# A change to a kernel

A Trainium2 kernel in Tile for eight cores. Each change is traced through the code before it is run; then its result is given, and at the end why.

## The inputs

From the reference program:

~~~python
D_MODEL = 2048
BATCH = 1
SEQ = 512
DEPTH = 1
DEC_BATCH = 1
DEC_SEQ = 256
PAST_LEN = 128
ATTN_HEADS = 16
ATTN_HEAD_DIM = 128
ATTN_WIDTH = ATTN_HEADS * ATTN_HEAD_DIM
DILATED_PATTERNS = ((128, 1), (512, 4), (2048, 16))
N_BUCKETS = 32
BUCKET_MAX_DIST = 1024
SSM_HEADS = 32
SSM_HEAD_DIM = 64
SSM_WIDTH = SSM_HEADS * SSM_HEAD_DIM
SSM_GROUPS = 4
SSM_HEADS_PER_GROUP = SSM_HEADS // SSM_GROUPS
SSM_STATE = 128
CONV_WIDTH = 5
CHUNK = 128
CONV_CH = SSM_WIDTH + 2 * SSM_GROUPS * SSM_STATE
MIX_WIDTH = ATTN_WIDTH + SSM_WIDTH
IN_COLS = 4 * ATTN_WIDTH + SSM_WIDTH + CONV_CH + 2 * SSM_HEADS
EPS = 1e-6
kernel_name = "hybrid_dilated_attn_ssd_encoder"
_drawn_inputs = setup_float32
def setup_float32(seed: int = 0) -> dict:
    key = jax.random.key(0)
    ks = jax.random.split(key, 16)
    f32 = jnp.float32
    dt0 = jnp.exp(jax.random.uniform(ks[8], (DEPTH, SSM_HEADS), f32) * (math.log(0.1) - math.log(0.001))
                  + math.log(0.001))
    dt1 = jnp.exp(jax.random.uniform(ks[9], (DEPTH, SSM_HEADS), f32) * (math.log(0.1) - math.log(0.001))
                  + math.log(0.001))
    return {
        "x_prompt": jax.random.normal(ks[0], (BATCH, SEQ, D_MODEL), f32),
        "x_sample": jax.random.normal(ks[1], (DEC_BATCH, DEC_SEQ, D_MODEL), f32),
        "pre_norm_g": 1.0 + 0.1 * jax.random.normal(ks[2], (DEPTH, D_MODEL), f32),
        "w_in": jax.random.normal(ks[3], (DEPTH, D_MODEL, IN_COLS), f32) * D_MODEL ** -0.5,
        "rel_bias_table": 0.5 * jax.random.normal(ks[4], (N_BUCKETS, ATTN_HEADS), f32),
        "attn_norm_g": 1.0 + 0.1 * jax.random.normal(ks[5], (DEPTH, ATTN_WIDTH), f32),
        "conv_w": jax.random.normal(ks[6], (DEPTH, CONV_WIDTH, CONV_CH), f32) * CONV_WIDTH ** -0.5,
        "conv_b": 0.02 * jax.random.normal(ks[7], (DEPTH, CONV_CH), f32),
        "dt_bias_fwd": dt0 + jnp.log(-jnp.expm1(-dt0)),
        "dt_bias_bwd": dt1 + jnp.log(-jnp.expm1(-dt1)),
        "a_log_fwd": jnp.log(jax.random.uniform(ks[10], (DEPTH, SSM_HEADS), f32, 1.0, 16.0)),
        "a_log_bwd": jnp.log(jax.random.uniform(ks[11], (DEPTH, SSM_HEADS), f32, 1.0, 16.0)),
        "d_skip": 1.0 + 0.1 * jax.random.normal(ks[12], (DEPTH, SSM_HEADS), f32),
        "ssm_norm_g": 1.0 + 0.1 * jax.random.normal(ks[13], (DEPTH, SSM_WIDTH), f32),
        "w_out": jax.random.normal(ks[14], (DEPTH, MIX_WIDTH, D_MODEL), f32) * MIX_WIDTH ** -0.5,
        "post_norm_g": 1.0 + 0.1 * jax.random.normal(ks[15], (DEPTH, D_MODEL), f32),
    }
def setup_float32(seed=0):
    import zlib
    import numpy as np
    out = dict(_drawn_inputs(seed))
    spreads = {}
    factors = {'conv_b': 2.956}
    for name, (base, spread) in spreads.items():
        noise = np.random.default_rng([zlib.crc32(name.encode()), seed]).standard_normal(out[name].shape)
        drawn = base * np.exp(spread * noise) if base else spread * noise
        out[name] = __import__('jax').numpy.asarray(drawn.astype(out[name].dtype))
    for name, factor in factors.items():
        out[name] = (out[name] * factor).astype(out[name].dtype)
    return out
def setup_inputs():
    return {k: jnp.asarray(v).astype(jnp.bfloat16) for k, v in setup_float32(0).items()}
~~~

## The kernel

This version passes the check below. Parts that the changes do not touch are left out, as marked.

~~~python
import math
import numpy as np
import ml_dtypes
import concourse.bass as bass
from concourse import mybir
BF = mybir.dt.bfloat16
F32 = mybir.dt.float32
AF = mybir.ActivationFunctionType
OP = mybir.AluOpType
AX = mybir.AxisListType
G8 = [list(range(8))]
EPS = 1e-6
C8 = ("core_a", "core_b", "hbm")
def input_shard_spec():
    return {
        "rel_bias_table": (None, C8),
# ... lines 17 to 24 left out
        "post_norm_g": (None, C8),
# ... lines 26 to 32 left out
        / np.float32(math.log(1024 / max_exact)) * np.float32(nb - max_exact)
    ).astype(np.int32)
    large = np.minimum(large, nb - 1)
    return np.where(rel > 0, nb, 0) + np.where(n < max_exact, n, large)
def _consts():
    i = np.arange(128)
    u, l = i[:, None], i[None, :]
    mats = np.stack([u == l, u <= l, u >= l, u > l, u < l, np.ones((128, 128), bool)], 1)
    mats = mats.astype(np.float32).astype(ml_dtypes.bfloat16)
    d = np.arange(1024) - 511
    b = _bucket(d)
    onehot = (np.arange(32)[:, None] == b[None, :]).astype(np.float32).astype(ml_dtypes.bfloat16)
    a = np.abs(d)
    c = (a <= 64).astype(int) + ((a % 4 == 0) & (a <= 256)) + ((a % 16 == 0) & (a <= 1024))
    logc = np.where(c > 0, np.log(np.maximum(c, 1).astype(np.float64)), -1e30).astype(np.float32)
    return mats, onehot, np.ascontiguousarray(logc[None, :])
def kernel(tc, ins, outs):
    nc = tc.nc
    pid = nc.sync.partition_id()
    mats_np, onehot_np, logc_np = _consts()
    mats_d = nc.inline_tensor(mats_np, name="c_mats")
    onehot_d = nc.inline_tensor(onehot_np, name="c_onehot")
    logc_d = nc.inline_tensor(logc_np, name="c_logc")
    scr = nc.dram_tensor("bias_scr", [2, 128, 1024], F32)
    SC = 1.0 / math.sqrt(128.0)
    w_in = ins["w_in"]
    wsrc = w_in[0].rearrange("(k p) c -> p k c", p=128)
    xp, xs_in = ins["x_prompt"], ins["x_sample"]
    import contextlib
    with contextlib.ExitStack() as st:
        cp = st.enter_context(tc.sbuf_pool(name="const", bufs=1))
        wp = st.enter_context(tc.sbuf_pool(name="work", bufs=2))
        hp = st.enter_context(tc.sbuf_pool(name="hpool", bufs=1))
        pj = st.enter_context(tc.psum_pool(name="pj", bufs=3))
# ... lines 67 to 72 stand in the diff
        mats = cp.tile([128, 6, 128], BF, name="mats")
        nc.sync.dma_start(out=mats[:, 0, :], in_=mats_d[:, 0, :])
        ident = mats[:, 0, :]
        prow = cp.tile([16, 128], BF, name="prow")
        nc.scalar.dma_start(out=prow[:], in_=ins["pre_norm_g"][0].rearrange("(k p) -> k p", p=128))
        mhalf = cp.tile([128, 16], F32, name="mhalf")
        nc.gpsimd.memset(mhalf[:], -0.5)
        def load_w(name, off, n, eng=None):
            t = cp.tile([128, 16, 264], BF, name=name, tag="w256", bufs=3)[:, :, 0:256] if n == 256 else cp.tile([128, 16, n], BF, name=name)
            for h in range(2):
                nc.sync.dma_start(out=t[:, h * 8:(h + 1) * 8, :], in_=wsrc[:, h * 8:(h + 1) * 8, bass.ds(off, n)])
            return t
        w_bc = cp.tile([128, 16, 128], BF, name="w_bc")
        w_xs = cp.tile([128, 16, 264], BF, name="w_xs", tag="w256", bufs=3)[:, :, 0:256]
        def load_bcxs(h):
            hs = slice(h * 8, h * 8 + 8)
            nc.sync.dma_start(out=w_bc[:, hs, :], in_=wsrc[:, hs, bass.ds(pid * 128 + 12288, 128)])
            nc.sync.dma_start(out=w_xs[:, hs, :], in_=wsrc[:, hs, bass.ds(pid * 256 + 10240, 256)])
        load_bcxs(0)
        x96n = cp.tile([128, 2048], BF, name="x96n", tag="b4b")[0:96, :]
        sq = x96n
        ss = cp.tile([96, 2], F32, name="ssx")
        nc.scalar.activation(sq[:, 0:1024], x96[:, 0:1024], AF.Square, accum_out=ss[:, 0:1])
        nc.vector.scalar_tensor_tensor(out=sq[:, 1024:2048], in0=x96[:, 1024:2048], scalar=1.0, in1=x96[:, 1024:2048],
                                       op0=OP.mult, op1=OP.mult, accum_out=ss[:, 1:2])
        rx = cp.tile([96, 2], F32, name="rx")
        nc.vector.tensor_tensor(out=rx[:, 0:1], in0=ss[:, 0:1], in1=ss[:, 1:2], op=OP.add)
        nc.vector.tensor_scalar(out=rx[:, 0:1], in0=rx[:, 0:1], scalar1=1.0 / 2048, scalar2=EPS, op0=OP.mult, op1=OP.add)
        nc.gpsimd.tensor_tensor(out=rx[:, 1:2], in0=rx[:, 0:1], in1=mhalf[0:96, 0:1], op=OP.pow)
        gpre = cp.tile([128, 16], BF, name="gpre")
        tpg = ptr.tile([128, 8, 128], BF, name="tp", tag="tp")
        nc.tensor.transpose(tpg[:, 0, 0:16], prow[:], ident[0:16, 0:16])
        nc.vector.tensor_copy(out=gpre[:], in_=tpg[:, 0, 0:16])
# ... lines 106 to 108 left out
        with tc.collective(replica_groups=G8, shared_outs=[t[:] for t in hTp + hTs], sems=4) as cc:
            incs = []
            for c in range(4):
                nc.vector.tensor_scalar(out=x96n[:, c * 512:(c + 1) * 512], in0=x96[:, c * 512:(c + 1) * 512],
                                        scalar1=rx[:, 1:2], scalar2=None, op0=OP.mult)
                tp = ptr.tile([128, 8, 128], BF, name="tp", tag="tp")
                for k in range(4):
                    kk = c * 4 + k
                    nc.tensor.transpose(tp[:, k, 0:96], x96n[:, kk * 128:(kk + 1) * 128], ident[0:96, 0:96])
                nc.vector.tensor_tensor(out=hloc[:, c * 4:c * 4 + 4, :], in0=tp[:, 0:4, 0:96],
                                        in1=gpre[:, c * 4:c * 4 + 4].unsqueeze(2).broadcast_to([128, 4, 96]), op=OP.mult)
                r = cc.sems[c]
                n = cc.remote_dma_broadcast_einops(hTp[c][:], hloc[:, c * 4:c * 4 + 4, 0:64], remote_sem=r,
                                                   repeat="R p k t -> S p k R t")
                n += cc.remote_dma_broadcast_einops(hTs[c][:], hloc[:, c * 4:c * 4 + 4, 64:96], remote_sem=r,
                                                    repeat="R p k t -> S p k R t")
                incs.append(n)
# ... lines 126 to 128 left out
            for c in range(4):
                cc.wait_inc(cc.sems[c], incs[c], acquire=[hTp[c][:], hTs[c][:]])
        w_zs = cp.tile([128, 16, 264], BF, name="w_zs", tag="w256", bufs=3)
        for h in range(2):
            nc.vector.tensor_copy(out=w_zs[0:1, h * 8:h * 8 + 1, 0:1], in_=hTs[1][0:1, 0, 0, 0:1])
        for h in range(2):
            nc.sync.dma_start(out=w_zs[:, h * 8:(h + 1) * 8, 0:256], in_=wsrc[:, h * 8:(h + 1) * 8, bass.ds(pid * 256 + 8192, 256)])
        nc.sync.dma_start(out=w_zs[:, :, 256:260], in_=wsrc[:, :, bass.ds(pid * 4 + 13312, 4)])
        nc.sync.dma_start(out=w_zs[:, :, 260:264], in_=wsrc[:, :, bass.ds(pid * 4 + 13344, 4)])
        nc.sync.dma_start(out=mats[:, 1:6, :], in_=mats_d[:, 1:6, :])
        qrow = cp.tile([22, 128], BF, name="qrow")
        cwsrc, cbsrc = ins["conv_w"], ins["conv_b"]
        for j, off in enumerate((pid * 256, pid * 256 + 128, pid * 128 + 2048)):
            nc.sync.dma_start(out=qrow[j * 6:j * 6 + 5, :], in_=cwsrc[0, :, bass.ds(off, 128)])
            nc.sync.dma_start(out=qrow[j * 6 + 5:j * 6 + 6, :], in_=cbsrc[:, bass.ds(off, 128)])
        nc.sync.dma_start(out=qrow[18:20, :], in_=ins["attn_norm_g"][0].rearrange("(k p) -> k p", p=128))
        nc.sync.dma_start(out=qrow[20:22, :], in_=ins["ssm_norm_g"][0].rearrange("(k p) -> k p", p=128))
        dtb = cp.tile([128, 8], BF, name="dtb")
        alog = cp.tile([128, 8], BF, name="alog")
        nc.sync.dma_start(out=dtb[:, 0:4], in_=ins["dt_bias_fwd"][0].partition_broadcast(128))
        nc.sync.dma_start(out=dtb[:, 4:8], in_=ins["dt_bias_bwd"][0].partition_broadcast(128))
        nc.sync.dma_start(out=alog[:, 0:4], in_=ins["a_log_fwd"][0].partition_broadcast(128))
        nc.sync.dma_start(out=alog[:, 4:8], in_=ins["a_log_bwd"][0].partition_broadcast(128))
        dsk = cp.tile([128, 4], BF, name="dsk")
        nc.sync.dma_start(out=dsk[:], in_=ins["d_skip"][0].partition_broadcast(128))
        def h_prompt(k):
            return hTp[k // 4][:, k % 4].rearrange("p r t -> p (r t)")
        def h_sample(k):
            return hTs[k // 4][:, k % 4].rearrange("p r t -> p (r t)")
        def h_tok(k, t):
            if t < 4:
                return h_prompt(k)[:, t * 128:(t + 1) * 128]
            return h_sample(k)[:, (t - 4) * 128:(t - 3) * 128]
        def proj_T(w, j):
            a = pj.tile([128, 512], F32, name="pa", tag="pj")
            b = pj.tile([128, 512], F32, name="pb", tag="pj")
            for k in range(16):
                nc.tensor.matmul(a[:], lhsT=w[:, k, j * 128:(j + 1) * 128], rhs=h_prompt(k), start=k == 0, stop=k == 15)
# ... lines 167 to 172 stand in the diff
            for i, (w, j) in enumerate(((w_bc, 0), (w_xs, 0), (w_xs, 1))):
                for k in range(4 * c, 4 * c + 4):
                    l = w[:, k, j * 128:(j + 1) * 128]
                    nc.tensor.matmul(pa[i][:], lhsT=l, rhs=h_prompt(k), start=k == 0, stop=k == 15)
                    nc.tensor.matmul(pb[i][:, 0:256], lhsT=l, rhs=h_sample(k), start=k == 0, stop=k == 15)
        tpq = ptr.tile([128, 8, 128], BF, name="tp", tag="tp")
        nc.tensor.transpose(tpq[:, 0, 0:22], qrow[:], ident[0:22, 0:22])
        cwf = cp.tile([128, 3, 6], F32, name="cwf")
        nc.vector.tensor_scalar(out=cwf[:].rearrange("p a b -> p (a b)"), in0=tpq[:, 0, 0:18], scalar1=0.5, scalar2=None, op0=OP.mult)
        gatt = cp.tile([128, 4], F32, name="gatt")
# ... lines 183 to 201 stand in the diff
                                               op0=OP.add, op1=OP.mult)
        bc_loc = cp.tile([128, 768], BF, name="bc_loc")
        conv_silu(pa[0], pb[0], 2, bc_loc)
        bc_all = cp.tile([128, 8, 768], BF, name="bc_all", tag="t12", bufs=2)
        with tc.collective(replica_groups=G8, shared_outs=[bc_all[:]], sems=1) as cc:
            (r,) = cc.sems
            n = cc.remote_dma_broadcast_einops(bc_all[:], bc_loc[:], remote_sem=r, repeat="R p t -> S p R t")
            cc.wait_inc(r, n, acquire=[bc_all[:]])
        BT = cp.tile([128, 768], BF, name="BT", tag="m0")
        CT = cp.tile([128, 768], BF, name="CT", tag="m1")
        grp = nc.sync.snap(pid // 2)
        nc.sync.dma_start(out=BT[:], in_=bc_all[:, bass.ds(grp, 1), :].rearrange("p a t -> p (a t)"))
        nc.sync.dma_start(out=CT[:], in_=bc_all[:, bass.ds(grp + 4, 1), :].rearrange("p a t -> p (a t)"))
# ... lines 215 to 221 stand in the diff
            conv_silu(pa[1 + j], pb[1 + j], j, xsT[j])
        dtr = cp.tile([128, 6, 8], F32, name="dtr")
        zg = cp.tile([128, 6, 256], BF, name="zg", tag="s1")
        for t in range(6):
            ps = pj.tile([128, 512], F32, name="pz", tag="pj")
# ... lines 227 to 234 stand in the diff
        dabs = cp.tile([128, 48], F32, name="dabs")
        dtrf = dtr[:].rearrange("p t h -> p (t h)")
        nc.scalar.activation(dabs[:], dtrf, AF.Abs)
        nc.scalar.activation(dabs[:], dabs[:], AF.Exp, scale=-1.0)
        ea = cp.tile([128, 8], F32, name="ea")
        nc.scalar.activation(ea[:], alog[:], AF.Exp)
        nc.scalar.activation(dabs[:], dabs[:], AF.Ln, bias=1.0)
        dt = cp.tile([128, 6, 8], F32, name="dt")
        dtf = dt[:].rearrange("p t h -> p (t h)")
        nc.vector.scalar_tensor_tensor(out=dtf, in0=dtrf, scalar=0.0, in1=dabs[:], op0=OP.max, op1=OP.add)
        adt = cp.tile([128, 2, 6, 4], F32, name="adt")
        for di in range(2):
            nc.vector.scalar_tensor_tensor(out=adt[:, di], in0=dt[:, :, di * 4:di * 4 + 4], scalar=-1.0,
                                           in1=ea[:, di * 4:di * 4 + 4].unsqueeze(1).broadcast_to([128, 6, 4]),
                                           op0=OP.mult, op1=OP.mult)
        mats32 = cp.tile([128, 6, 128], F32, name="mats32", tag="s2")
        nc.gpsimd.tensor_copy(out=mats32[:], in_=mats[:])
        psc = py.tile([128, 5, 24], F32, name="psc", tag="y")
        adf = adt[:, 0].rearrange("p t h -> p (t h)")
        adb = adt[:, 1].rearrange("p t h -> p (t h)")
        for i, (m, src) in enumerate(((1, adf), (3, adf), (2, adb), (4, adb))):
            nc.tensor.matmul(psc[:, i, :], lhsT=mats32[:, m, :], rhs=src, start=True, stop=True)
        psd = py.tile([128, 2, 24], F32, name="psd", tag="y")
        nc.tensor.matmul(psd[:].rearrange("p a b -> p (a b)"), lhsT=mats32[:, 5, :], rhs=adt[:].rearrange("p d t h -> p (d t h)"),
                         start=True, stop=True)
        eac = cp.tile([128, 4, 6, 4], F32, name="eac")
        nc.scalar.activation(eac[:].rearrange("p a t h -> p a (t h)"), psc[:, 0:4, :], AF.Exp)
        cd = cp.tile([128, 2, 6, 4], F32, name="cd")
        nc.scalar.activation(cd[:].rearrange("p a t h -> p a (t h)"), psd[:], AF.Exp)
        wst = cp.tile([128, 2, 6, 4], F32, name="wst")
        for di in range(2):
            nc.vector.tensor_tensor(out=wst[:, di], in0=dt[:, :, di * 4:di * 4 + 4], in1=eac[:, 1 + 2 * di], op=OP.mult)
        diagD = cp.tile([128, 2, 128], BF, name="diagD")
        for j in range(2):
            nc.vector.tensor_tensor(out=diagD[:, j, :].rearrange("p (h c) -> p h c", h=2), in0=ident.rearrange("p (h c) -> p h c", h=2),
                                    in1=dsk[:, 2 * j:2 * j + 2].unsqueeze(2).broadcast_to([128, 2, 64]), op=OP.mult)
        def bch(ap):
            return ap.unsqueeze(2).broadcast_to([128, 4, 64])
        def v4(ap):
            return ap.rearrange("p (h d) -> p h d", h=4)
        Bn = cp.tile([128, 6, 128], BF, name="Bn")
        xn = cp.tile([128, 6, 256], BF, name="xn")
        for t in range(6):
            tp = ptr.tile([128, 8, 128], BF, name="tp", tag="tp")
            nc.tensor.transpose(tp[:, 0, :], xsT[0][:, t * 128:(t + 1) * 128], ident)
            nc.tensor.transpose(tp[:, 1, :], xsT[1][:, t * 128:(t + 1) * 128], ident)
            nc.tensor.transpose(tp[:, 2, :], BT[:, t * 128:(t + 1) * 128], ident)
            nc.vector.tensor_copy(out=xn[:, t, :], in_=tp[:, 0:2, :].rearrange("p a b -> p (a b)"))
            nc.scalar.copy(Bn[:, t, :], tp[:, 2, :])
        prev = {}
        for di, seqs in ((0, ((0, 1, 2, 3), (4, 5))), (1, ((3, 2, 1, 0), (5, 4)))):
# ... lines 286 to 292 stand in the diff
                    pb16 = cp.tile([128, 256], BF, name=f"prev{di}_{b_}")
# ... lines 294 to 303 stand in the diff
                        cur = nxt
                    prev[(di, b_)] = pb16
# ... lines 306 to 329 stand in the diff
            ys = None
            for di in range(2):
# ... lines 332 to 338 stand in the diff
                    else:
                        nc.gpsimd.tensor_tensor(out=ys[:], in0=ys[:], in1=yo[:], op=OP.add)
            psy = py.tile([128, 256], F32, name="psy", tag="y")
            for h in range(4):
                o = psy[:, h * 64:(h + 1) * 64]
                nc.tensor.matmul(o, lhsT=xsT[h // 2][:, t * 128:(t + 1) * 128],
# ... lines 345 to 354 stand in the diff
            (r,) = cc.sems
            n = cc.remote_dma_broadcast_einops(sss_all[:], sss[:], remote_sem=r, repeat="R p t -> S p R t")
            cc.wait_inc(r, n, acquire=[sss_all[:]])
        spair = cp.tile([128, 2, 6], F32, name="spair")
        nc.sync.dma_start(out=spair[:], in_=sss_all[:, bass.ds(grp * 2, 2), :])
        rs = cp.tile([128, 2, 6], F32, name="rs")
        nc.vector.tensor_tensor(out=rs[:, 0], in0=spair[:, 0], in1=spair[:, 1], op=OP.add)
        nc.vector.tensor_scalar(out=rs[:, 0], in0=rs[:, 0], scalar1=1.0 / 512, scalar2=EPS, op0=OP.mult, op1=OP.add)
        nc.gpsimd.tensor_tensor(out=rs[:, 1], in0=rs[:, 0], in1=mhalf[:, 0:6], op=OP.pow)
# ... lines 364 to 370 stand in the diff
                nc.tensor.transpose(tp[:, j, :], yn[:, j * 128:(j + 1) * 128], ident)
# ... lines 372 to 401 stand in the diff
            a, b = proj_T(w_q, h)
            nc.scalar.activation(qT[:, h, 0:512], a[:], AF.Copy, scale=SC)
            nc.scalar.activation(qT[:, h, 512:768], b[:, 0:256], AF.Copy, scale=SC)
            a, b = proj_T(w_k, h)
            nc.scalar.copy(kT[:, h, 0:512], a[:])
# ... lines 407 to 433 stand in the diff
            nc.scalar.copy(vn[:, t, :], ps[:, 0:256])
# ... lines 435 to 452 stand in the diff
            po2 = pj.tile([128, 512], F32, name="po2", tag="pj")
            for jt in range(2):
                nc.tensor.matmul(po2[:, 0:256], lhsT=vn[:, 4 + jt, h * 128:(h + 1) * 128], rhs=PTs[h][:, jt, :], start=jt == 0, stop=jt == 1)
# ... lines 456 to 465 stand in the diff
                nc.tensor.matmul(psq[:, t:t + 1], lhsT=osq[h][:, t * 128:(t + 1) * 128], rhs=mats[:, 5, 0:1], start=h == 0, stop=h == 1)
# ... lines 467 to 473 stand in the diff
        ra = cp.tile([128, 2, 6], F32, name="ra")
        nc.vector.tensor_reduce(out=ra[:, 0], in_=sso_all[:].rearrange("p r t -> p t r"), axis=AX.X, op=OP.add)
        nc.vector.tensor_scalar(out=ra[:, 0], in0=ra[:, 0], scalar1=1.0 / 2048, scalar2=EPS, op0=OP.mult, op1=OP.add)
        nc.gpsimd.tensor_tensor(out=ra[:, 1], in0=ra[:, 0], in1=mhalf[:, 0:6], op=OP.pow)
        w_o = []
        for i in (1, 0):
            t_ = cp.tile([128, 16, 264], BF, name=f"w_o{i}", tag="w256", bufs=3)[:, :, 0:256]
# ... lines 481 to 533 stand in the diff
~~~

## The check

Each version is built for the chip and then run in the instruction-level simulator with its race detector on. The run must end, and the outputs must be finite and agree with the reference within bounds. A version can fail by a data race, a semaphore race, a deadlock, NaN or inf, wrong values, a read of memory that it has not written, or a refusal by the build. The simulator fills memory that was never written with NaN and refuses most reads of bytes that still belong to an earlier tile. Tile gives a tile its slot at its first write; tiles of one tag take their slots in the order in which the code first writes them, while other ready work may be reordered; a deadlock over slots is found when the kernel is built.

## Change 1, to the kernel above

~~~diff
--- before.py
+++ after.py
@@ -67,6 +67,8 @@
         ptr = st.enter_context(tc.psum_pool(name="ptr", bufs=2))
         pe_ = st.enter_context(tc.psum_pool(name="pe", bufs=2))
         py = st.enter_context(tc.psum_pool(name="py", bufs=1))
+        wps_stack = contextlib.ExitStack()
+        wps = wps_stack.enter_context(tc.sbuf_pool(name="ssmw", bufs=2))
         x96 = cp.tile([128, 2048], BF, name="x96", tag="b4a")[0:96, :]
         nc.sync.dma_start(out=x96[0:64, :], in_=xp[0, bass.ds(pid * 64, 64), :])
         nc.scalar.dma_start(out=x96[64:96, :], in_=xs_in[0, bass.ds(nc.scalar.partition_id() * 32, 32), :])
@@ -167,6 +169,23 @@
             for k in range(16):
                 nc.tensor.matmul(b[:, 0:256], lhsT=w[:, k, j * 128:(j + 1) * 128], rhs=h_sample(k), start=k == 0, stop=k == 15)
             return a, b
+        tab = cp.tile([32, 2], BF, name="tab")
+        nc.sync.dma_start(out=tab[:], in_=ins["rel_bias_table"][:, :])
+        oneh = cp.tile([32, 1024], BF, name="oneh")
+        nc.sync.dma_start(out=oneh[:], in_=onehot_d[:])
+        logc = cp.tile([128, 1024], F32, name="logc", tag="b4b")
+        nc.sync.dma_start(out=logc[:], in_=logc_d[0].partition_broadcast(128))
+        TB = cp.tile([128, 2, 896], F32, name="TB")
+        tabb = cp.tile([32, 2, 128], BF, name="tabb")
+        nc.vector.tensor_copy(out=tabb[:], in_=tab[:].unsqueeze(2).broadcast_to([32, 2, 128]))
+        for h in range(2):
+            bv = cp.tile([128, 1024], F32, name="bv", tag="b4a")
+            for i in range(2):
+                psv = ptr.tile([128, 512], F32, name="psv", tag="tp")
+                nc.tensor.matmul(psv[:], lhsT=tabb[:, h, :], rhs=oneh[:, i * 512:(i + 1) * 512], start=True, stop=True)
+                nc.vector.tensor_tensor(out=bv[:, i * 512:(i + 1) * 512], in0=psv[:], in1=logc[:, i * 512:(i + 1) * 512], op=OP.add)
+            nc.sync.dma_start(out=scr[h], in_=bv[:])
+            nc.sync.dma_start(out=TB[:, h, :], in_=bass.AP(scr, h * 128 * 1024 + 127, [[1023, 128], [1, 896]]))
         pa = [pj.tile([128, 512], F32, name="pa", tag="pj") for _ in range(3)]
         pb = [pe_.tile([128, 512], F32, name="pbe", tag="e") for _ in range(2)] + [py.tile([128, 256], F32, name="pby", tag="y")]
         for c in range(4):
@@ -183,19 +202,19 @@
         nc.vector.tensor_copy(out=gatt[:], in_=tpq[:, 0, 18:22])
         gssm = gatt[:, 2:4]
         def conv_silu(a, b, j, out):
-            u = wp.tile([128, 776], BF, name="u")
+            u = wps.tile([128, 776], BF, name="u")
             nc.gpsimd.memset(u[:, 0:2], 0.0)
             nc.gpsimd.memset(u[:, 514:518], 0.0)
             nc.gpsimd.memset(u[:, 774:776], 0.0)
             nc.scalar.copy(u[:, 2:514], a[:])
             nc.scalar.copy(u[:, 518:774], b[:, 0:256])
-            acc = wp.tile([128, 772], F32, name="acc", bufs=1)
+            acc = wps.tile([128, 772], F32, name="acc", bufs=1)
             nc.vector.tensor_scalar(out=acc[:], in0=u[:, 0:772], scalar1=cwf[:, j, 0:1], scalar2=cwf[:, j, 5:6],
                                     op0=OP.mult, op1=OP.add)
             for i in range(1, 5):
                 nc.vector.scalar_tensor_tensor(out=acc[:], in0=u[:, i:i + 772], scalar=cwf[:, j, i:i + 1], in1=acc[:],
                                                op0=OP.mult, op1=OP.add)
-            th = wp.tile([128, 772], F32, name="th", bufs=1)
+            th = wps.tile([128, 772], F32, name="th", bufs=1)
             nc.scalar.activation(th[:], acc[:], AF.Tanh)
             for o, i, n in ((0, 0, 512), (512, 516, 256)):
                 nc.vector.scalar_tensor_tensor(out=out[:, o:o + n], in0=th[:, i:i + n], scalar=1.0, in1=acc[:, i:i + n],
@@ -215,7 +234,6 @@
         w_q = load_w("w_q", pid * 256, 256)
         w_k = load_w("w_k", pid * 256 + 2048, 256)
         wosrc = ins["w_out"][0].rearrange("(k p) c -> p k c", p=128)
-        xres = cp.tile([128, 6, 256], BF, name="xres")
         gpost = cp.tile([128, 256], BF, name="gpost")
         xsT = [cp.tile([128, 768], BF, name=f"xsT{j}") for j in range(2)]
         for j in range(2):
@@ -227,8 +245,8 @@
             for k in range(16):
                 nc.tensor.matmul(ps[:, 0:264], lhsT=h_tok(k, t), rhs=w_zs[:, k, :], start=k == 0, stop=k == 15)
             nc.vector.tensor_tensor(out=dtr[:, t, :], in0=ps[:, 256:264], in1=dtb[:], op=OP.add)
-            zh = wp.tile([128, 256], F32, name="zh")
-            tz = wp.tile([128, 256], F32, name="tz")
+            zh = wps.tile([128, 256], F32, name="zh")
+            tz = wps.tile([128, 256], F32, name="tz")
             nc.scalar.activation(tz[:], ps[:, 0:256], AF.Tanh, scale=0.5)
             nc.scalar.activation(zh[:], ps[:, 0:256], AF.Copy, scale=0.5)
             nc.vector.scalar_tensor_tensor(out=zg[:, t, :], in0=tz[:], scalar=1.0, in1=zh[:], op0=OP.add, op1=OP.mult)
@@ -286,7 +304,7 @@
             for seq in seqs:
                 cur = None
                 for a_, b_ in zip(seq[:-1], seq[1:]):
-                    xw = wp.tile([128, 256], BF, name="xw")
+                    xw = wps.tile([128, 256], BF, name="xw")
                     nc.vector.tensor_tensor(out=v4(xw[:]), in0=v4(xn[:, a_, :]), in1=bch(wst[:, di, a_, :]), op=OP.mult)
                     pst = py.tile([128, 256], F32, name="pst", tag="y")
                     nc.tensor.matmul(pst[:], lhsT=Bn[:, a_, :], rhs=xw[:], start=True, stop=True)
@@ -294,10 +312,10 @@
                     if cur is None:
                         nc.scalar.copy(pb16[:], pst[:])
                         if len(seq) > 2:
-                            cur = wp.tile([128, 256], F32, name="cur", bufs=3)
+                            cur = wps.tile([128, 256], F32, name="cur", bufs=3)
                             nc.vector.tensor_copy(out=cur[:], in_=pst[:])
                     else:
-                        nxt = wp.tile([128, 256], F32, name="cur", bufs=3)
+                        nxt = wps.tile([128, 256], F32, name="cur", bufs=3)
                         nc.vector.tensor_tensor(out=v4(nxt[:]), in0=v4(cur[:]), in1=bch(cd[:, di, a_, :]), op=OP.mult)
                         nc.vector.tensor_tensor(out=nxt[:], in0=nxt[:], in1=pst[:], op=OP.add)
                         nc.scalar.copy(pb16[:], nxt[:])
@@ -306,24 +324,24 @@
         yg = cp.tile([128, 6, 256], BF, name="yg", tag="s3")
         sss = cp.tile([128, 6], F32, name="sss")
         for t in range(6):
-            V = [wp.tile([128, 4, 128], BF, name=f"V{d}") for d in range(2)]
+            V = [wps.tile([128, 4, 128], BF, name=f"V{d}") for d in range(2)]
             for di in range(2):
                 nc.gpsimd.tensor_tensor(out=V[di][:], in0=mats[:, 1 + di, :].unsqueeze(1).broadcast_to([128, 4, 128]),
                                         in1=adt[:, di, t, :].unsqueeze(2).broadcast_to([128, 4, 128]), op=OP.mult)
             pse = pe_.tile([128, 512], F32, name="pse", tag="e")
             nc.tensor.matmul(pse[:], lhsT=mats[:, 3, :], rhs=V[0][:].rearrange("p h l -> p (h l)"), start=True, stop=False)
             nc.tensor.matmul(pse[:], lhsT=mats[:, 4, :], rhs=V[1][:].rearrange("p h l -> p (h l)"), start=False, stop=True)
-            E_ = wp.tile([128, 4, 128], BF, name="E_")
+            E_ = wps.tile([128, 4, 128], BF, name="E_")
             nc.scalar.activation(E_[:].rearrange("p h l -> p (h l)"), pse[:], AF.Exp)
             psb = pe_.tile([128, 512], F32, name="psb", tag="e")
             nc.tensor.matmul(psb[:, 0:128], lhsT=BT[:, t * 128:(t + 1) * 128], rhs=CT[:, t * 128:(t + 1) * 128], start=True, stop=True)
             Mt, xf = [], []
             for di in range(2):
-                cbm = wp.tile([128, 128], BF, name=f"cbm{di}")
+                cbm = wps.tile([128, 128], BF, name=f"cbm{di}")
                 nc.vector.tensor_tensor(out=cbm[:], in0=psb[:, 0:128], in1=mats[:, 1 + di, :], op=OP.mult)
-                m_ = wp.tile([128, 4, 128], BF, name=f"Mt{di}")
+                m_ = wps.tile([128, 4, 128], BF, name=f"Mt{di}")
                 nc.vector.tensor_tensor(out=m_[:], in0=E_[:], in1=cbm[:].unsqueeze(1).broadcast_to([128, 4, 128]), op=OP.mult)
-                x_ = wp.tile([128, 256], BF, name=f"xf{di}")
+                x_ = wps.tile([128, 256], BF, name=f"xf{di}")
                 nc.vector.tensor_tensor(out=v4(x_[:]), in0=v4(xn[:, t, :]), in1=bch(dt[:, t, di * 4:di * 4 + 4]), op=OP.mult)
                 Mt.append(m_)
                 xf.append(x_)
@@ -332,7 +350,7 @@
                 if (di, t) in prev:
                     pso = pe_.tile([128, 512], F32, name="pso", tag="e")
                     nc.tensor.matmul(pso[:, 0:256], lhsT=CT[:, t * 128:(t + 1) * 128], rhs=prev[(di, t)][:], start=True, stop=True)
-                    yo = wp.tile([128, 256], F32, name=f"yo{di}")
+                    yo = wps.tile([128, 256], F32, name=f"yo{di}")
                     nc.vector.tensor_tensor(out=v4(yo[:]), in0=v4(pso[:, 0:256]), in1=bch(eac[:, 2 * di, t, :]), op=OP.mult)
                     if ys is None:
                         ys = yo
@@ -345,10 +363,10 @@
                                  rhs=diagD[:, h // 2, (h % 2) * 64:(h % 2) * 64 + 64], start=True, stop=False)
                 nc.tensor.matmul(o, lhsT=Mt[0][:, h, :], rhs=xf[0][:, h * 64:(h + 1) * 64], start=False, stop=False)
                 nc.tensor.matmul(o, lhsT=Mt[1][:, h, :], rhs=xf[1][:, h * 64:(h + 1) * 64], start=False, stop=True)
-            yt = wp.tile([128, 256], F32, name="yt")
+            yt = wps.tile([128, 256], F32, name="yt")
             nc.vector.tensor_tensor(out=yt[:], in0=psy[:], in1=ys[:], op=OP.add)
             nc.gpsimd.tensor_tensor(out=yg[:, t, :], in0=yt[:], in1=zg[:, t, :], op=OP.mult)
-            ysq = wp.tile([128, 256], BF, name="ysq")
+            ysq = wps.tile([128, 256], BF, name="ysq")
             nc.scalar.activation(ysq[:], yg[:, t, :], AF.Square, accum_out=sss[:, t:t + 1])
         sss_all = cp.tile([128, 8, 6], F32, name="sss_all")
         with tc.collective(replica_groups=G8, shared_outs=[sss_all[:]], sems=1) as cc:
@@ -364,7 +382,7 @@
         mixS = cp.tile([128, 2, 768], BF, name="mixS", tag="b3")
         gssf = gssm
         for t in range(6):
-            yn = wp.tile([128, 256], BF, name="yn")
+            yn = wps.tile([128, 256], BF, name="yn")
             nc.vector.tensor_scalar(out=yn[:], in0=yg[:, t, :], scalar1=rs[:, 1, t:t + 1], scalar2=None, op0=OP.mult)
             tp = ptr.tile([128, 8, 128], BF, name="tp", tag="tp")
             for j in range(2):
@@ -372,30 +390,12 @@
             for j in range(2):
                 nc.scalar.activation(mixS[:, j, t * 128:(t + 1) * 128], tp[:, j, :], AF.Copy, scale=gssf[:, j:j + 1])
         mixS_all = [cp.tile([128, 8, 768], BF, name=f"mixS_all{j}", tag="t12", bufs=2) for j in range(2)]
-        for j in range(2):
-            with tc.collective(replica_groups=G8, shared_outs=[mixS_all[j][:]], sems=1) as cc:
-                (r,) = cc.sems
-                n = cc.remote_dma_broadcast_einops(mixS_all[j][:], mixS[:, j, :], remote_sem=r, repeat="R p t -> S p R t")
-                cc.wait_inc(r, n, acquire=[mixS_all[j][:]])
+        with tc.collective(replica_groups=G8, shared_outs=[t[:] for t in mixS_all], sems=2) as cc:
+            for j in range(2):
+                n = cc.remote_dma_broadcast_einops(mixS_all[j][:], mixS[:, j, :], remote_sem=cc.sems[j], repeat="R p t -> S p R t")
+                cc.wait_inc(cc.sems[j], n, acquire=[mixS_all[j][:]])
         w_v = load_w("w_v", pid * 256 + 4096, 256)
         w_za = load_w("w_za", pid * 256 + 6144, 256)
-        tab = cp.tile([32, 2], BF, name="tab")
-        nc.scalar.dma_start(out=tab[:], in_=ins["rel_bias_table"][:, :])
-        oneh = cp.tile([32, 1024], BF, name="oneh")
-        nc.scalar.dma_start(out=oneh[:], in_=onehot_d[:])
-        logc = cp.tile([128, 1024], F32, name="logc", tag="b4b")
-        nc.scalar.dma_start(out=logc[:], in_=logc_d[0].partition_broadcast(128))
-        TB = cp.tile([128, 2, 896], F32, name="TB")
-        tabb = cp.tile([32, 2, 128], BF, name="tabb")
-        nc.vector.tensor_copy(out=tabb[:], in_=tab[:].unsqueeze(2).broadcast_to([32, 2, 128]))
-        for h in range(2):
-            bv = cp.tile([128, 1024], F32, name="bv", tag="b4a")
-            for i in range(2):
-                psv = pe_.tile([128, 512], F32, name="psv", tag="e")
-                nc.tensor.matmul(psv[:], lhsT=tabb[:, h, :], rhs=oneh[:, i * 512:(i + 1) * 512], start=True, stop=True)
-                nc.vector.tensor_tensor(out=bv[:, i * 512:(i + 1) * 512], in0=psv[:], in1=logc[:, i * 512:(i + 1) * 512], op=OP.add)
-            nc.sync.dma_start(out=scr[h], in_=bv[:])
-            nc.sync.dma_start(out=TB[:, h, :], in_=bass.AP(scr, h * 128 * 1024 + 127, [[1023, 128], [1, 896]]))
         qT = cp.tile([128, 2, 768], BF, name="qT")
         kT = cp.tile([128, 2, 768], BF, name="kT")
         for h in range(2):
@@ -407,27 +407,26 @@
             nc.scalar.copy(kT[:, h, 512:768], b[:, 0:256])
         PTp = [cp.tile([128, 4, 512], BF, name=f"PTp{h}") for h in range(2)]
         PTs = [cp.tile([128, 2, 256], BF, name=f"PTs{h}") for h in range(2)]
-        for h in range(2):
-            for t in range(6):
-                nk, base, it = (512, 0, t) if t < 4 else (256, 512, t - 4)
-                pss = pe_.tile([128, 512], F32, name="pss", tag="e")
-                nc.tensor.matmul(pss[:, 0:nk], lhsT=qT[:, h, t * 128:(t + 1) * 128], rhs=kT[:, h, base:base + nk], start=True, stop=True)
-                sn = wp.tile([128, 512], F32, name="sn", tag="f512", bufs=4)
-                nm = wp.tile([128, 3], F32, name="nm", bufs=4)
-                o = 384 - 128 * it
-                nc.vector.tensor_tensor_reduce(out=sn[:, 0:nk], in0=pss[:, 0:nk], in1=TB[:, h, o:o + nk], scale=-1.0, scalar=3.0e38,
-                                               op0=OP.add, op1=OP.min, accum_out=nm[:, 0:1])
-                pr = wp.tile([128, 512], BF, name="pr")
-                nc.scalar.activation(pr[:, 0:nk], sn[:, 0:nk], AF.Exp, scale=-1.0, bias=nm[:, 0:1], accum_out=nm[:, 1:2])
-                nc.vector.reciprocal(out=nm[:, 2:3], in_=nm[:, 1:2])
-                nc.vector.tensor_scalar(out=pr[:, 0:nk], in0=pr[:, 0:nk], scalar1=nm[:, 2:3], scalar2=None, op0=OP.mult)
-                tp = ptr.tile([128, 8, 128], BF, name="tp", tag="tp")
-                for jt in range(nk // 128):
-                    nc.tensor.transpose(tp[:, jt, :], pr[:, jt * 128:(jt + 1) * 128], ident)
-                dst = PTp[h] if t < 4 else PTs[h]
-                nc.vector.tensor_copy(out=dst[:, :, it * 128:(it + 1) * 128], in_=tp[:, 0:nk // 128, :])
+        def scores(h, t):
+            nk, base, it = (512, 0, t) if t < 4 else (256, 512, t - 4)
+            pss = pe_.tile([128, 512], F32, name="pss", tag="e")
+            nc.tensor.matmul(pss[:, 0:nk], lhsT=qT[:, h, t * 128:(t + 1) * 128], rhs=kT[:, h, base:base + nk], start=True, stop=True)
+            sn = wp.tile([128, 512], F32, name="sn", tag="f512", bufs=4)
+            nm = wp.tile([128, 3], F32, name="nm", bufs=4)
+            o = 384 - 128 * it
+            nc.vector.tensor_tensor_reduce(out=sn[:, 0:nk], in0=pss[:, 0:nk], in1=TB[:, h, o:o + nk], scale=-1.0, scalar=3.0e38,
+                                           op0=OP.add, op1=OP.min, accum_out=nm[:, 0:1])
+            pr = wp.tile([128, 512], BF, name="pr")
+            nc.scalar.activation(pr[:, 0:nk], sn[:, 0:nk], AF.Exp, scale=-1.0, bias=nm[:, 0:1], accum_out=nm[:, 1:2])
+            nc.vector.reciprocal(out=nm[:, 2:3], in_=nm[:, 1:2])
+            nc.vector.tensor_scalar(out=pr[:, 0:nk], in0=pr[:, 0:nk], scalar1=nm[:, 2:3], scalar2=None, op0=OP.mult)
+            tp = ptr.tile([128, 8, 128], BF, name="tp", tag="tp")
+            for jt in range(nk // 128):
+                nc.tensor.transpose(tp[:, jt, :], pr[:, jt * 128:(jt + 1) * 128], ident)
+            dst = PTp[h] if t < 4 else PTs[h]
+            nc.vector.tensor_copy(out=dst[:, :, it * 128:(it + 1) * 128], in_=tp[:, 0:nk // 128, :])
         vn = cp.tile([128, 6, 256], BF, name="vn", tag="s2")
-        for t in range(6):
+        def v_tile(t):
             ps = pj.tile([128, 512], F32, name="pz", tag="pj")
             for k in range(16):
                 nc.tensor.matmul(ps[:, 0:256], lhsT=h_tok(k, t), rhs=w_v[:, k, :], start=k == 0, stop=k == 15)
@@ -435,18 +434,20 @@
         gh = cp.tile([128, 2], F32, name="gh")
         nc.vector.tensor_scalar(out=gh[:], in0=gatt[:, 0:2], scalar1=0.5, scalar2=None, op0=OP.mult)
         zga = cp.tile([128, 2, 768], BF, name="zga", tag="s3")
-        for h in range(2):
-            a, b = proj_T(w_za, h)
-            for src, o, n in ((a, 0, 512), (b, 512, 256)):
-                tz = wp.tile([128, 512], F32, name="tza", tag="f512", bufs=4)
-                zh = wp.tile([128, 512], F32, name="zha", tag="f512", bufs=4)
-                nc.scalar.activation(tz[:, 0:n], src[:, 0:n], AF.Tanh, scale=0.5)
-                nc.scalar.activation(zh[:, 0:n], src[:, 0:n], AF.Copy, scale=gh[:, h:h + 1])
-                nc.vector.scalar_tensor_tensor(out=zga[:, h, o:o + n], in0=tz[:, 0:n], scalar=1.0, in1=zh[:, 0:n], op0=OP.add, op1=OP.mult)
+        def za_part(h, part):
+            o, n, rhs = ((0, 512, h_prompt), (512, 256, h_sample))[part]
+            ps = pj.tile([128, 512], F32, name="pza", tag="pj")
+            for k in range(16):
+                nc.tensor.matmul(ps[:, 0:n], lhsT=w_za[:, k, h * 128:(h + 1) * 128], rhs=rhs(k), start=k == 0, stop=k == 15)
+            tz = wp.tile([128, 512], F32, name="tza", tag="f512", bufs=4)
+            zh = wp.tile([128, 512], F32, name="zha", tag="f512", bufs=4)
+            nc.scalar.activation(tz[:, 0:n], ps[:, 0:n], AF.Tanh, scale=0.5)
+            nc.scalar.activation(zh[:, 0:n], ps[:, 0:n], AF.Copy, scale=gh[:, h:h + 1])
+            nc.vector.scalar_tensor_tensor(out=zga[:, h, o:o + n], in0=tz[:, 0:n], scalar=1.0, in1=zh[:, 0:n], op0=OP.add, op1=OP.mult)
         mixA = [cp.tile([128, 768], BF, name=f"mixA{h}", tag=f"m{h}") for h in range(2)]
         mixA_all = [hp.tile([128, 8, 768], BF, name=f"mixA_all{h}", offset=h * 12288) for h in range(2)]
         osq = [cp.tile([128, 768], BF, name=f"osq{h}") for h in range(2)]
-        for h in range(2):
+        def pv(h):
             po = pj.tile([128, 512], F32, name="po", tag="pj")
             for jt in range(4):
                 nc.tensor.matmul(po[:], lhsT=vn[:, jt, h * 128:(h + 1) * 128], rhs=PTp[h][:, jt, :], start=jt == 0, stop=jt == 3)
@@ -456,10 +457,21 @@
             for src, o, n in ((po, 0, 512), (po2, 512, 256)):
                 nc.vector.tensor_tensor(out=mixA[h][:, o:o + n], in0=src[:, 0:n], in1=zga[:, h, o:o + n], op=OP.mult)
                 nc.scalar.activation(osq[h][:, o:o + n], src[:, 0:n], AF.Square)
-            with tc.collective(replica_groups=G8, shared_outs=[mixA_all[h][:]], sems=1) as cc:
-                (r,) = cc.sems
-                n = cc.remote_dma_broadcast_einops(mixA_all[h][:], mixA[h][:], remote_sem=r, repeat="R p t -> S p R t")
-                cc.wait_inc(r, n, acquire=[mixA_all[h][:]])
+        for t in range(6):
+            scores(0, t)
+            v_tile(t)
+        za_part(0, 0)
+        za_part(0, 1)
+        pv(0)
+        for t in range(6):
+            scores(1, t)
+            if t < 2:
+                za_part(1, t)
+        pv(1)
+        with tc.collective(replica_groups=G8, shared_outs=[t[:] for t in mixA_all], sems=2, stream="att") as cc:
+            for h in range(2):
+                n = cc.remote_dma_broadcast_einops(mixA_all[h][:], mixA[h][:], remote_sem=cc.sems[h], repeat="R p t -> S p R t")
+                cc.wait_inc(cc.sems[h], n, acquire=[mixA_all[h][:]])
         psq = py.tile([128, 8], F32, name="psq", tag="y")
         for t in range(6):
             for h in range(2):
@@ -467,7 +479,7 @@
         sso = cp.tile([128, 6], F32, name="sso")
         nc.vector.tensor_copy(out=sso[:], in_=psq[:, 0:6])
         sso_all = cp.tile([128, 8, 6], F32, name="sso_all")
-        with tc.collective(replica_groups=G8, shared_outs=[sso_all[:]], sems=1) as cc:
+        with tc.collective(replica_groups=G8, shared_outs=[sso_all[:]], sems=1, stream="att") as cc:
             (r,) = cc.sems
             n = cc.remote_dma_broadcast_einops(sso_all[:], sso[:], remote_sem=r, repeat="R p t -> S p R t")
             cc.wait_inc(r, n, acquire=[sso_all[:]])
@@ -481,53 +493,59 @@
             for h in range(2):
                 nc.sync.dma_start(out=t_[:, h * 8:h * 8 + 8, :], in_=wosrc[:, i * 16 + h * 8:i * 16 + h * 8 + 8, :])
             w_o.insert(0, t_)
-        nc.sync.dma_start(out=xres[:, 0:4, :], in_=xp[0, :, bass.ds(pid * 256, 256)].rearrange("(t p) c -> p t c", p=128))
-        nc.sync.dma_start(out=xres[:, 4:6, :], in_=xs_in[0, :, bass.ds(pid * 256, 256)].rearrange("(t p) c -> p t c", p=128))
-        nc.scalar.dma_start(out=gpost[:], in_=ins["post_norm_g"][0].partition_broadcast(128))
+        nc.sync.dma_start(out=gpost[:], in_=ins["post_norm_g"][0].partition_broadcast(128))
         osb = cp.tile([128, 6, 256], BF, name="osb", tag="s1")
-        for t in range(6):
+        wps_stack.close()
+        fp = st.enter_context(tc.sbuf_pool(name="fin", bufs=1))
+        xr = []
+        def load_x(t):
+            x_ = fp.tile([128, 2048], BF, name="xr", tag="xr", bufs=4)
+            src = xp[0, t * 128:(t + 1) * 128, :] if t < 4 else xs_in[0, (t - 4) * 128:(t - 3) * 128, :]
+            nc.sync.dma_start(out=x_[:], in_=src)
+            xr.append(x_)
+        for t in range(4):
+            load_x(t)
+        def out_ssm(t):
             ps = pj.tile([128, 512], F32, name="pz", tag="pj")
             for j in range(2):
                 for R in range(8):
                     nc.tensor.matmul(ps[:, 0:256], lhsT=mixS_all[j][:, R, t * 128:(t + 1) * 128], rhs=w_o[1][:, 2 * R + j, :],
                                      start=R + j == 0, stop=R + j == 8)
             nc.scalar.copy(osb[:, t, :], ps[:, 0:256])
-        for g in range(3):
-            ssf = cp.tile([128, 2], F32, name=f"ssf{g}")
-            pre = cp.tile([128, 2, 256], F32, name=f"pre{g}", tag="pre", bufs=2)
-            for i in range(2):
-                t = 2 * g + i
+        fa = [fp.tile([128, 8, 258], BF, name=f"fa{t}") for t in range(6)]
+        for t in range(3):
+            out_ssm(t)
+        with tc.collective(replica_groups=G8, shared_outs=[f[:] for f in fa], sems=6, stream="fin") as cc:
+            for t in range(6):
                 ps = pj.tile([128, 512], F32, name="pz", tag="pj")
                 for j in range(2):
                     for R in range(8):
                         nc.tensor.matmul(ps[:, 0:256], lhsT=mixA_all[j][:, R, t * 128:(t + 1) * 128], rhs=w_o[0][:, 2 * R + j, :],
                                          start=R + j == 0, stop=R + j == 8)
-                nc.vector.scalar_tensor_tensor(out=pre[:, i, :], in0=ps[:, 0:256], scalar=ra[:, 1, t:t + 1], in1=osb[:, t, :],
+                pre = fp.tile([128, 256], F32, name="pre", tag="pre", bufs=2)
+                nc.vector.scalar_tensor_tensor(out=pre[:], in0=ps[:, 0:256], scalar=ra[:, 1, t:t + 1], in1=osb[:, t, :],
                                                op0=OP.mult, op1=OP.add)
-                psq_ = wp.tile([128, 256], BF, name="presq")
-                nc.scalar.activation(psq_[:], pre[:, i, :], AF.Square, accum_out=ssf[:, i:i + 1])
-            ssf_all = cp.tile([128, 8, 2], F32, name=f"ssf_all{g}")
-            with tc.collective(replica_groups=G8, shared_outs=[ssf_all[:]], sems=1) as cc:
-                (r,) = cc.sems
-                n = cc.remote_dma_broadcast_einops(ssf_all[:], ssf[:], remote_sem=r, repeat="R p t -> S p R t")
-                cc.wait_inc(r, n, acquire=[ssf_all[:]])
-            rf = cp.tile([128, 2, 2], F32, name=f"rf{g}")
-            nc.vector.tensor_reduce(out=rf[:, 0], in_=ssf_all[:].rearrange("p r t -> p t r"), axis=AX.X, op=OP.add)
-            nc.vector.tensor_scalar(out=rf[:, 0], in0=rf[:, 0], scalar1=1.0 / 2048, scalar2=EPS, op0=OP.mult, op1=OP.add)
-            nc.gpsimd.tensor_tensor(out=rf[:, 1], in0=rf[:, 0], in1=mhalf[:, 0:2], op=OP.pow)
-            fin = cp.tile([128, 2, 256], BF, name=f"fin{g}")
-            for i in range(2):
-                t = 2 * g + i
-                nc.vector.tensor_tensor(out=pre[:, i, :], in0=pre[:, i, :], in1=gpost[:], op=OP.mult)
-                nc.vector.scalar_tensor_tensor(out=fin[:, i, :], in0=pre[:, i, :], scalar=rf[:, 1, i:i + 1], in1=xres[:, t, :],
+                sb = fp.tile([128, 258], BF, name="sb", tag="sb", bufs=3)
+                psq_ = fp.tile([128, 256], BF, name="presq", tag="presq", bufs=2)
+                nc.scalar.activation(psq_[:], pre[:], AF.Square, accum_out=sb[:, 256:258].bitcast(F32))
+                nc.vector.tensor_tensor(out=sb[:, 0:256], in0=pre[:], in1=gpost[:], op=OP.mult)
+                n = cc.remote_dma_broadcast_einops(fa[t][:], sb[:], remote_sem=cc.sems[t], repeat="R p c -> S p R c")
+                cc.wait_inc(cc.sems[t], n, acquire=[fa[t][:]])
+                if t < 3:
+                    out_ssm(t + 3)
+                rf = fp.tile([128, 2], F32, name="rf", tag="rf", bufs=2)
+                nc.vector.tensor_reduce(out=rf[:, 0:1], in_=fa[t][:].rearrange("p r c -> p (r c)").bitcast(F32).rearrange("p (r c) -> p r c", r=8)[:, :, 128],
+                                        axis=AX.X, op=OP.add)
+                nc.vector.tensor_scalar(out=rf[:, 0:1], in0=rf[:, 0:1], scalar1=1.0 / 2048, scalar2=EPS, op0=OP.mult, op1=OP.add)
+                nc.gpsimd.tensor_tensor(out=rf[:, 1:2], in0=rf[:, 0:1], in1=mhalf[:, 0:1], op=OP.pow)
+                x3 = xr[t][:].rearrange("p (r c) -> p r c", r=8)
+                dst = outs[0][0, t * 128:(t + 1) * 128, :] if t < 4 else outs[1][0, (t - 4) * 128:(t - 3) * 128, :]
+                sc = fp.tile([128, 4, 256], BF, name="sc", tag="sc", bufs=2)
+                nc.scalar.activation(sc[:], fa[t][:, 4:8, 0:256], AF.Copy, scale=rf[:, 1:2])
+                nc.vector.scalar_tensor_tensor(out=x3[:, 0:4, :], in0=fa[t][:, 0:4, 0:256], scalar=rf[:, 1:2], in1=x3[:, 0:4, :],
                                                op0=OP.mult, op1=OP.add)
-            fin_all = cp.tile([128, 16, 264], BF, name=f"fin_all{g}", tag="w256", bufs=3)[:].rearrange("p a b -> p (a b)")[:, 0:4096].rearrange("p (r i c) -> p r i c", r=8, i=2)
-            with tc.collective(replica_groups=G8, shared_outs=[fin_all], sems=1) as cc:
-                (r,) = cc.sems
-                n = cc.remote_dma_broadcast_einops(fin_all, fin[:], remote_sem=r, repeat="R p i c -> S p R i c")
-                cc.wait_inc(r, n, acquire=[fin_all])
-            for i in range(2):
-                t = 2 * g + i
-                dst = outs[0][0, t * 128:(t + 1) * 128, :] if t < 4 else outs[1][0, (t - 4) * 128:(t - 3) * 128, :]
-                eng = nc.sync if i == 0 else nc.scalar
-                eng.dma_start(out=dst.rearrange("p (r c) -> p r c", r=8), in_=fin_all[:, :, i, :])
+                nc.sync.dma_start(out=dst[:, 0:1024], in_=xr[t][:, 0:1024])
+                nc.vector.tensor_tensor(out=x3[:, 4:8, :], in0=sc[:], in1=x3[:, 4:8, :], op=OP.add)
+                nc.sync.dma_start(out=dst[:, 1024:2048], in_=xr[t][:, 1024:2048])
+                if t < 2:
+                    load_x(t + 4)
~~~

### Trace

1. The diff, hunk by hunk.
- Setup: a new SBUF pool `wps` ("ssmw", bufs=2) on its own ExitStack.
- After `proj_T`: the bias block (`tab`, `oneh`, `logc`, `TB`, `tabb`, `bv`, `psv`) moves here. Its loads are on sync, and `psv` is in `ptr` tag "tp" instead of `pe_` tag "e".
- conv, z gate, SSM and `yn`: work tiles move from `wp` to `wps`.
- `xres` is removed.
- `mixS_all`: one collective with two semaphores.
- Attention: `scores`, `v_tile`, `za_part` and `pv` become functions and are interleaved. `mixA_all` is one collective, stream "att".
- `sso_all`: stream "att".
- End: `wps` closes and pool `fp` opens. `xr`, `fa`, `pre`, `sb`, `presq`, `rf` and `sc` are new. One six-semaphore collective carries unnormalised rows plus the sum of squares, and outputs are written in halves.

2. Bias block, tags. Can `logc` (b4b) and `bv` (b4a) take their slots this early? b4a holds `x96`, last read by the `tensor_scalar` of c=3. b4b holds `x96n`, last read by the transposes of c=3. Both come earlier and depend on nothing in this block. `bv` is [128,1024] F32 = 4096 bytes, as is `x96`. The h=1 `bv` waits for the DMA `out=scr[h], in_=bv[:]` of h=0, which needs nothing from h=1. No cycle.

3. Bias block, PSUM. `psv` is 512 F32 = 2048 bytes, and `tp` is 8*128 BF16 = 2048 bytes, so both fit one bank. Four `psv` tiles rotate through two slots, each released by its `tensor_tensor` add. `tpq` comes next in that tag. pa takes three pj slots, and pb takes two e and one y; none is held by `psv`. Each `psv` gets one matmul with start and stop over its whole width, so no group is split.

4. Bias block, data. `tab` is [32,2], loaded from the sharded table; `tabb` is written before the matmuls; `oneh` is fully loaded. `TB` reads `scr` at h*131072+127 with step 1023: for p=127 and column 895 the relative offset is 127+129921+895 = 130943, below 131072. Plane h is written just before. The Trainium skill warns that two DMAs on one queue are not ordered, so the read needs a semaphore. Tile generates waits from the access pair on `scr`, a pair the diff leaves intact. `TB` is read much later, in `scores`.

5. Pool `wps`. Is any of its tiles used after `wps_stack.close()`? The moved names are u, acc, th, zh, tz, xw, cur, V, E_, cbm, Mt, xf, yo, yt, ysq and yn. The last use is the transpose of `yn`, before `mixS_all`. The attention tiles sn, nm, pr, tza and zha stay in `wp`, and `presq` moves to `fp`. `wps` is the last SBUF pool opened, so closing it is last in, first out.

6. Space. ssmw: u 3104, acc 3088, th 3088, zh and tz 4096, xw 1024, cur 3072, V 4096, E_ 2048, cbm 1024, Mt 4096, xf 2048, yo 4096, yt 2048, ysq 1024, yn 1024; total 38976. fin: xr 4*4096 = 16384, fa 6*4128 = 24768, pre 2048, sb 1548, presq 1024, rf 16, sc 4096; total 49884. The region shared by the two grows by 10908 over what those work tiles held. Removed: xres 3072, pre 4096, fin 3072, ssf 24, ssf_all 192, rf 48, presq 1024; total 11528. The net is 620 bytes less. Padding each tile to 128 bytes would add about 1190 and take away about 890, still not a growth. The absolute total cannot be formed with certainty because the hloc and hTp lines are left out, but the passing version needed no less.

7. `mixS_all`. Tag t12 has two slots: bc_all, mixS_all0, then mixS_all1 in bc_all's slot. bc_all's readers are the BT and CT loads, long before. Semaphores: j=0 waits `cc.sems[0]` for its own n, and j=1 waits `cc.sems[1]`. No increment can serve the other wait.

8. Weight slots, w256 with 3: w_xs, w_zs, w_q; w_k after w_xs; w_v after w_zs; w_za after w_q; w_o1 after w_k; w_o0 after w_v. w_v ends with `v_tile(5)`, which comes before the w_o loads. Neither load waits for something that follows it on sync.

9. Interleaved attention. `scores(0,t)` then `v_tile(t)`: t=0 has nk 512 and o=384; t=3 has o=0; t=5 has nk 256, it=1, o=256, so o+nk = 512, within 896. `pv(0)` needs PTp[0], PTs[0], all six vn and zga[0], all written by then. `za_part(1, t)` runs for t=0 and 1, that is parts 0 and 1, so zga[1] is complete before `pv(1)`. f512 has four slots, and each scores or za_part call holds at most two at once; pj holds at most po and po2 at once. No slot waits on a later tile.

10. `mixA_all` sits in `hp` at offsets 0 and 12288. Does a peer overwrite hT while it is still read? `za_part(1,1)` is the last reader of h_sample and precedes the collective in the code. Both broadcasts now sit after `pv(1)`, and `shared_outs` declares both targets, so this core's readiness depends on the release of the bytes beneath. The code does not send after `pv(0)`.

11. `fa` lies over ssmw bytes. Can a peer write while this core still reads `yn`? All six are in `shared_outs`, and a new pool's tiles wait for the accesses of the old bytes. The peers got through the att collectives first, which need `mixA` from every core; that is further separation.

12. `sb`. `accum_out=sb[:, 256:258].bitcast(F32)` is byte 512 of a 516-byte row; both are multiples of 4, so the Trainium skill's element alignment rule for SBUF operands holds. The accumulator stays F32. The product fills 0:256, so all 258 columns are written before the broadcast.

13. Reading it back. `fa` is 8*258 BF16 = 1032 F32, split r=8, c=129; column 128 is byte 512 of each row, the F32 just sent. The reduce gives [128,1]. An F32's low half viewed as BF16 can carry a NaN pattern (exponent bits all ones, about 1 in 256). Is it ever computed on as BF16? The STT and `sc` read 0:256 only, and the DMA carries it without a cast. Arithmetic never sees it; whether the simulator inspects a copied NaN pattern cannot be read from the code. This remains a small risk.

14. Final loop. t=0: sems[0], `out_ssm(3)`, rf, x3 halves, outputs, `load_x(4)`. `load_x(4)` takes xr[0]'s slot after both output DMAs of t=0, which are ahead of it on sync. t=1 gives xr[5]. t=5 reads xr[5] and osb[5], written by `out_ssm(5)` at t=2. sb has three slots and pre two; each is released by work of an earlier t. Peers wait only on the same t, and sending t needs only earlier rows, so there is no cycle between cores.

15. Values. Before: pre*gpost*rf + x. Now pre*gpost is rounded to BF16, half the columns once more in `sc`, then x is added. Each rounding is about 2^-9 relative, the size of the BF16 output's own. Column r*256+c of x3 matches core r, as in the old output. In-place x3 has identical input and output patterns, so the overlap warning for shifted operands does not apply. The STT has two SBUF inputs, both starting at partition 0.

16. Weighing. No certain fault was found. The riskiest new access is the F32 sum carried inside the BF16 row; it closes on `accum_out=sb[:, 256:258].bitcast(F32)` matched by `[:, :, 128]` with r=8. The remaining risks are a finiteness check on the packed bits and the tightness of space, which did not grow. The forecast is a pass.

Verdict before the run: it passes the check (chance of passing: 75 in 100).

### Result

The version produced NaN or inf.

~~~text
concourse.bass_interp.WorkerFailure: Worker process crashed during simulation: 1 (exit code 1), 2 (exit code 1), 3 (exit code 1), 4 (exit code 1), 5 (exit code 1), 6 (exit code 1), 7 (exit code 1)
Worker 1 raised bass_rust.NonfiniteError: sb_1737 has 1 nan elements, 0.0030281007751937986%
(The other workers' errors are in this exception's `raised`, and on stderr.)
~~~

## Trying a fix

Step 13 names it: worker 1's one NaN is 1/(128*258), 0.003028%, so `sb_1737` was read as BF16, with half of the `accum_out` sum; step 13 doubted only `fa`. Storing `sb` and `fa` as F32 makes the copied words finite; only products need a BF16 view.

~~~diff
--- before.py
+++ after.py
@@ -513,5 +513,5 @@
                                      start=R + j == 0, stop=R + j == 8)
             nc.scalar.copy(osb[:, t, :], ps[:, 0:256])
-        fa = [fp.tile([128, 8, 258], BF, name=f"fa{t}") for t in range(6)]
+        fa = [fp.tile([128, 8, 129], F32, name=f"fa{t}") for t in range(6)]
         for t in range(3):
             out_ssm(t)
@@ -526,8 +526,8 @@
                 nc.vector.scalar_tensor_tensor(out=pre[:], in0=ps[:, 0:256], scalar=ra[:, 1, t:t + 1], in1=osb[:, t, :],
                                                op0=OP.mult, op1=OP.add)
-                sb = fp.tile([128, 258], BF, name="sb", tag="sb", bufs=3)
+                sb = fp.tile([128, 129], F32, name="sb", tag="sb", bufs=3)
                 psq_ = fp.tile([128, 256], BF, name="presq", tag="presq", bufs=2)
-                nc.scalar.activation(psq_[:], pre[:], AF.Square, accum_out=sb[:, 256:258].bitcast(F32))
-                nc.vector.tensor_tensor(out=sb[:, 0:256], in0=pre[:], in1=gpost[:], op=OP.mult)
+                nc.scalar.activation(psq_[:], pre[:], AF.Square, accum_out=sb[:, 128:129])
+                nc.vector.tensor_tensor(out=sb[:, 0:128].bitcast(BF), in0=pre[:], in1=gpost[:], op=OP.mult)
                 n = cc.remote_dma_broadcast_einops(fa[t][:], sb[:], remote_sem=cc.sems[t], repeat="R p c -> S p R c")
                 cc.wait_inc(cc.sems[t], n, acquire=[fa[t][:]])
@@ -535,5 +535,6 @@
                     out_ssm(t + 3)
                 rf = fp.tile([128, 2], F32, name="rf", tag="rf", bufs=2)
-                nc.vector.tensor_reduce(out=rf[:, 0:1], in_=fa[t][:].rearrange("p r c -> p (r c)").bitcast(F32).rearrange("p (r c) -> p r c", r=8)[:, :, 128],
+                fb = fa[t][:].rearrange("p r c -> p (r c)").bitcast(BF).rearrange("p (r c) -> p r c", r=8)
+                nc.vector.tensor_reduce(out=rf[:, 0:1], in_=fa[t][:, :, 128],
                                         axis=AX.X, op=OP.add)
                 nc.vector.tensor_scalar(out=rf[:, 0:1], in0=rf[:, 0:1], scalar1=1.0 / 2048, scalar2=EPS, op0=OP.mult, op1=OP.add)
@@ -542,6 +543,6 @@
                 dst = outs[0][0, t * 128:(t + 1) * 128, :] if t < 4 else outs[1][0, (t - 4) * 128:(t - 3) * 128, :]
                 sc = fp.tile([128, 4, 256], BF, name="sc", tag="sc", bufs=2)
-                nc.scalar.activation(sc[:], fa[t][:, 4:8, 0:256], AF.Copy, scale=rf[:, 1:2])
-                nc.vector.scalar_tensor_tensor(out=x3[:, 0:4, :], in0=fa[t][:, 0:4, 0:256], scalar=rf[:, 1:2], in1=x3[:, 0:4, :],
+                nc.scalar.activation(sc[:], fb[:, 4:8, 0:256], AF.Copy, scale=rf[:, 1:2])
+                nc.vector.scalar_tensor_tensor(out=x3[:, 0:4, :], in0=fb[:, 0:4, 0:256], scalar=rf[:, 1:2], in1=x3[:, 0:4, :],
                                                op0=OP.mult, op1=OP.add)
                 nc.sync.dma_start(out=dst[:, 0:1024], in_=xr[t][:, 0:1024])
~~~

Each F32 word of a product pair takes its exponent from one finite BF16 value, so it is finite; word 128 is the sum itself. The rows stay 516 and 4128 bytes, so space and broadcast bytes are unchanged. The new risk is the narrowing `bitcast(BF)`. The final loop past the first send has not been seen to run, so a race there could still show. A pass is likely. Chance of passing: 84 in 100.

The patched version passed the check.

The pass confirms that storing `sb` and `fa` as F32 ends the refusal; the patched version was not run on a chip. The same bytes are written, sent and summed as before, so only the check is quieted, and nothing of the change is given up. The `fa` hunks were not tested apart from those of `sb`. The printed code packs an F32 value into BF16 columns at no other place.

## Why change 1 failed

The rule comes from the check: a version fails by NaN or inf. The message and the patched run show that a tile's bytes are judged in the dtype in which they are seen. The low half of an F32 is arbitrary mantissa bits, and 254 of 65536 BF16 patterns are NaN. Before the change the sums travelled in `ssf`, an F32 tile of its own, and the BF16 rows in `fin`.

On a chip only the checker objects: the BF16 reads take columns 0:256, the sum is reduced through an F32 view, and the broadcast joins equal dtypes (not run).

The trace in hindsight. Step 13 found the place and then let it go. It put the odds at "about 1 in 256" and called the result "a small risk", without multiplying by the number of sums. With 128 sums per tile, six tiles and eight cores there are 6144 words, and that rate predicts about 24 NaNs.

It settled only that BF16 arithmetic does not see the pattern, and left open whether the simulator inspects a copied NaN. The check as stated says that a version fails by NaN or inf, and `sb = fp.tile([128, 258], BF, ...)` with a broadcast of `sb[:]` gives the dtype under which those bytes would be seen. Step 12 closed on alignment and an F32 accumulator, and did not ask this of `sb`. Step 16 named a finiteness check on the packed bits as a remaining risk, but repeated that closure and forecast a pass.

Step 7 is loosely worded: `cc.wait_inc` executes no wait by default. It declares the count, and later accesses of the acquired buffer wait. Its conclusion, separate semaphores per broadcast, stands.

To carry over. When a change packs an F32 value into a BF16 tile through a bitcast, ask in which dtype the simulator sees the bytes, and multiply the chance of a NaN pattern by the number of packed words. Declaring the tile F32 and viewing finite BF16 pairs inside it keeps each word finite, as long as the packed value is finite.
